# A change to a kernel

A Trainium2 kernel in raw Bass. Each change is traced through the code before it is run; then its result is given, and at the end why.

## The inputs

From the reference program:

~~~python
D_MODEL = 1024
BATCH = 1
SEQ = 128
DEPTH = 2
DEC_BATCH = 1
DEC_SEQ = 256
PAST_LEN = 128
GRID_W = 64
GDN_HEADS = 4
GDN_DK = 128
GDN_DV = 128
GDN_W = GDN_HEADS * GDN_DV
SHORT_CONV = 5
GDN_CHUNK = 64
GLA_HEADS = 4
GLA_DK = 64
GLA_DV = 128
GLA_KW = GLA_HEADS * GLA_DK
GLA_VW = GLA_HEADS * GLA_DV
GLA_RANK = 16
GLA_TAU = 16.0
GLA_CHUNK = 64
DIFF_HEADS = 4
DIFF_DH = 64
DIFF_VD = 2 * DIFF_DH
DIFF_QW = DIFF_HEADS * 2 * DIFF_DH
DIFF_VW = DIFF_HEADS * DIFF_VD
Q_BLOCK = 128
ROPE_THETA = 10000.0
MIX_W = 512
N_BRANCH = 3
N_EXPERTS = 16
N_GROUPS = 4
GROUP_SIZE = N_EXPERTS // N_GROUPS
TOP_K = 2
D_FF = 512
ALPHA = (2 * DEPTH) ** 0.25
BETA_INIT = (8 * DEPTH) ** -0.25
EPS = 1e-6
IN_SIZES = (3 * GDN_W, GDN_W, 2 * GDN_HEADS, 2 * GDN_HEADS,
            GLA_KW, GLA_KW, GLA_VW, GLA_VW, 2 * GLA_RANK,
            DIFF_QW, DIFF_QW, DIFF_VW, N_BRANCH * D_MODEL)
IN_SPLITS = tuple(sum(IN_SIZES[:i + 1]) for i in range(len(IN_SIZES) - 1))
D_IN = sum(IN_SIZES)
~~~

The reference program's inputs, by name, type and shape:

~~~text
x_prompt: float32 [1, 128, 1024]
x_sample: float32 [1, 256, 1024]
c: float32 [1, 1024]
state_gdn: float32 [1, 2, 2, 4, 128, 128]
state_gla: float32 [1, 2, 2, 4, 64, 128]
cache_k: float32 [1, 2, 128, 4, 128]
cache_v: float32 [1, 2, 128, 4, 128]
c_ctx: float32 [1024]
w_mod: float32 [2, 1024, 6144]
b_mod: float32 [2, 6144]
w_in: float32 [2, 1024, 8240]
gdn_conv: float32 [2, 5, 1536]
gdn_a_log: float32 [2, 2, 4]
gdn_dt_bias: float32 [2, 2, 4]
gdn_norm: float32 [2, 128]
gla_w_gate: float32 [2, 2, 16, 256]
gla_b_gate: float32 [2, 2, 256]
gla_norm: float32 [2, 128]
diff_lambda: float32 [2, 4, 64]
diff_norm: float32 [2, 128]
w_branch: float32 [2, 3, 512, 1024]
w_out: float32 [2, 1024, 1024]
ln_g: float32 [2, 2, 1024]
ln_b: float32 [2, 2, 1024]
router_w: float32 [1024, 16]
router_b: float32 [16]
exp_w_gate: float32 [2, 16, 1024, 512]
exp_w_up: float32 [2, 16, 1024, 512]
exp_w_down: float32 [2, 16, 512, 1024]
~~~

## The kernel

This version passes the check below. Parts that the changes do not touch are left out, as marked.

~~~python
from contextlib import ExitStack
import concourse.bass as bass
import numpy as np
from concourse import mybir
F32 = mybir.dt.float32
U32 = mybir.dt.uint32
ALU = mybir.AluOpType
ACT = mybir.ActivationFunctionType
AX = mybir.AxisListType
P = 128
D = 1024
KC = D // P
DEPTH = 2
SEQ, DEC = 128, 256
T = (SEQ + DEC) // P
TOK = T * P
# ... lines 17 to 25 left out
E = 16
NG = 4
ALPHA = (2 * DEPTH) ** 0.25
# ... lines 29 to 32 left out
CW = TOK + 2
COL = (0, SEQ + 2, SEQ + 2 + P)
IN_COL = dict(qkv=0, z=1536, ba=2048, gqk=2064, gv=2576, r=3088, lr=3600, dq=3632, dk=4144, dv=4656, merge=5168)
RING = 3
SLOTS = 64
MORE = TOK * 2 // SLOTS
JOBS = E + MORE + 2
PAIRS_MAX = (E + MORE) // 2
EP = E + 1
CHUNK_W = KC * W5
PAIRS = ((0, 0), (1, 2), (2, 1))
def lam_init(l):
    return 0.8 - 0.6 * float(np.exp(-0.3 * l))
def constants():
    k, i = np.arange(P)[:, None], np.arange(P)[None, :]
    same = (k // HALF) == (i // HALF)
    mats = dict(ident=k == i, tri0=k <= i, tri1=k >= i, ones=np.ones((P, P)))
    for n in range(LEVELS):
        b = 1 << n
        lower = (k // (2 * b) == i // (2 * b)) & (k // b % 2 == 0) & (i // b % 2 == 1)
        mats[f"level0_{n}"], mats[f"level1_{n}"] = lower, lower.T
    base = i // HALF * HALF
    for d in range(DIR):
        upto = lambda t: same & ((k <= t) if d == 0 else (k >= t))
        ref = base + (HALF // 2 if d == 0 else HALF // 2 - 1)
# ... lines 58 to 67 stand in the diff
    pos = np.arange(DEC)
    inv = np.float32(10000.0) ** (-np.arange(0, 32, 2, dtype=np.float32) / np.float32(32))
    rot = np.zeros((DEC, 2, 2, 2, 16), np.float32)
    for half, where in enumerate((pos // 64, pos % 64)):
        ang = where.astype(np.float32)[:, None] * inv[None, :]
        rot[:, 0, half] = np.cos(ang)[:, None, :]
        rot[:, 1, half, 0], rot[:, 1, half, 1] = -np.sin(ang), np.sin(ang)
    cols["rope"] = rot.reshape(2, P, 128).transpose(1, 0, 2).reshape(P, 256)
    at, where = 0, {}
    for n, m in cols.items():
        where[n] = (at, m.shape[1])
        at += m.shape[1]
    return np.ascontiguousarray(np.concatenate(list(cols.values()), axis=1), np.float32), where
def program(nc, a, consts, y_prompt, y_sample, new_gdn, new_gla, new_k, new_v):
    order, place, dense_end = [], {}, []
    _, cwhere = constants()
    with ExitStack() as ctx:
# ... lines 85 to 87 left out
        def sem(name):
            if name not in sems:
                sems[name] = ctx.enter_context(nc.semaphore(name))
            return sems[name]
        cst = sb("cst", sum(w for _, w in cwhere.values()))
        x = sb("x", T * D)
        xt = sb("xt", KC * TOK)
        ring = sb("ring", RING * CHUNK_W)
        gate = sb("gate", 2 * D)
        modt = sb("modt", DEPTH * 96)
        bcol = sb("bcol", DEPTH * 48)
        crow = sb("crow", P, 16)
        scol = sb("scol", KC * 32)
        mrow = sb("mrow", W5)
        router = sb("router", KC * E)
        rbias = sb("rbias", E)
        wsmall = sb("wsmall", DEPTH * KC * 48)
        convrow = sb("convrow", DEPTH * P, 12 * TAPS)
        convc = sb("convc", 12 * TAPS)
        par = sb("par", DEPTH * 656)
        wgate = sb("wgate", DEPTH * W5, 33)
        lrt = sb("lrt", TOK, 33)
# ... lines 110 to 113 left out
        otok = sb("otok", T * W5)
# ... lines 115 to 123 left out
        banks = [ctx.enter_context(nc.psum_tensor(f"bank{b}", [P, W5], F32)) for b in range(8)]
        bank_full = [sem(f"bank{b}_full") for b in range(8)]
        bank_free = [sem(f"bank{b}_free") for b in range(8)]
        slot_in = [sem(f"slot{s}_in") for s in range(RING)]
        def c(name, a0=None, a1=None):
            at, w = cwhere[name]
            return cst[:, at + (a0 or 0):at + (w if a1 is None else a1)]
        def fan(ap, n):
            return ap.unsqueeze(1).broadcast_to([ap.shape[0], n, ap.shape[-1]])
        def wide(ap, w):
            return ap.unsqueeze(2).broadcast_to([ap.shape[0], ap.shape[1], w])
        xv = x[:, :].rearrange("p (t d) -> p t d", t=T)
        xtv = xt[:, :].rearrange("p (k t) -> p k t", k=KC)
        gatev = gate[:, :].rearrange("p (c d) -> p c d", c=2)
        modv = modt[:, :].rearrange("p (l j c) -> p l j c", l=DEPTH, c=2)
        mod_bank = banks[7]
        qk = qkvp[:, :].rearrange("p (m w) -> p m w", m=12)
        ot = qkvp[:, 0:12 * TOK].rearrange("p (m t) -> p m t", m=12)
# ... lines 142 to 153 left out
        ov = otok[:, :].rearrange("p (t w) -> p t w", t=T)
        ring_in = [ring[:, s * CHUNK_W:(s + 1) * CHUNK_W].rearrange("p (k n) -> p k n", k=KC) for s in range(RING)]
        ring_dn = [ring[:, s * CHUNK_W:(s + 1) * CHUNK_W].rearrange("p (m n) -> p m n", m=4) for s in range(RING)]
        smv = wsmall[:, :].rearrange("p (l k n) -> p l k n", l=DEPTH, k=KC)
        rtv = router[:, :].rearrange("p (k e) -> p k e", k=KC)
# ... lines 159 to 163 left out
        jobs = ctx.enter_context(nc.sbuf_tensor("jobs", [1, 3 * JOBS + 1 + DEPTH], mybir.dt.int32))
        def col(at, n):
            return small[:, at:at + n]
        BETA, GG, GC, TOTC, EGC, ETOT, ETAIL, BEGC = (24 * n for n in range(8))
        AB, EXPA, LAM, LPROD, SS, RS, NM, SUMP, RP, ST, MV, RTR, GSEL, NMR = 192, 216, 224, 228, 360, 376, 392, 396, 400, 228, 428, 440, 1062, 1068
# ... lines 169 to 172 left out
        def take(pe, key):
            b = turn[0] % 7
            turn[0] += 1
            if filled[b]:
                pe.wait_ge(bank_free[b], filled[b])
            filled[b] += 1
            fills[key] = (b, filled[b], 0)
            return banks[b], bank_full[b]
        def full(eng, key, e=None):
            b, n, turn_ = fills[key]
            eng.wait_ge(bank_full[b], n if e is None else e * turn_ + n)
            return banks[b], bank_free[b]
        def drained(eng, key, e=None, back=0):
            b, n, turn_ = fills[key]
            eng.wait_ge(bank_free[b], n - back * turn_ if e is None else e * turn_ + (n - back * turn_))
        def arrived(eng, key, e=None):
            if key not in place:
                place[key] = len(order)
                order.append(key)
            n = place[key]
            first = 16 * (n // RING + 1)
            eng.wait_ge(slot_in[n % RING], first if e is None else e * 32 + first)
            return n % RING
        GD = dict(dt=0, a=1, lt=2, m=3, x=4, xt=5, y=6)
# ... lines 197 to 207 left out
        GL = dict(q_in=3, k_in=4, q_dec=5, k_tail=6)
# ... lines 209 to 229 left out
        EXPERT_BANKS = dict(out=(0, 1), gate=(2,), up=(3,), gather=(4, 5), turned=(6,), back=(7, 0, 1, 2, 3, 4),
# ... lines 231 to 241 left out
        def before_layer(eng, l):
# ... lines 243 to 245 left out
            return eng.value_load(jobs[0:1, BEFORE_AT + l:BEFORE_AT + l + 1], min_val=E // 2, max_val=l * PAIRS_MAX)
        def turns_of(eng, l):
            eng.wait_ge(sem("jobs_listed"), l + 1)
            return eng.value_load(jobs[0:1, TURNS_AT:TURNS_AT + 1], min_val=E // 2 - 1, max_val=PAIRS_MAX - 1)
# ... lines 250 to 258 left out
        chosen = col(RTR + 480, 48)
# ... lines 260 to 262 left out
        def branch_ot(act, l, br):
            for h in range(H):
                ps, free = full(act, ("ot", l, br, h))
                act.activation(ot[:, br * 4 + h, :], ps[:, 0:TOK], ACT.Copy).then_inc(free, 1)
        block = ctx.enter_context(nc.Block())
        def batch(l, p, d):
            return (l * 3 + p) * 2 + d
        @block.tensor
        def _(pe):
            pe.sem_inc(sem("expert_back_free"), len(EXPERT_BANKS["back"]))
            pe.wait_ge(sem("consts_in"), 16)
            pe.wait_ge(sem("cond_in"), 32)
            ps, ready = take(pe, "cond")
            pe.transpose(ps[:, 0:16], crow[0:16, :], c("ident")[0:16, 0:16]).then_inc(ready, 1)
            drained(pe, "cond")
            scv = scol[:, :].rearrange("p (k c) -> p k c", k=KC)
            def tokens_product(key, l, w_of, width=W5, scale_key=None):
                for t in range(T):
                    ps, ready = take(pe, (key, l, t))
                    for k in range(KC):
                        mm = pe.matmul(ps[:, 0:width], xtv[:, k, t * P:(t + 1) * P], w_of(k),
                                       start=(k == 0), stop=(k == KC - 1))
                    mm.then_inc(ready, 1)
            def transpose_x(l, which):
                for k in range(KC):
                    ps, ready = take(pe, ("xt", l, which, k))
                    for t in range(T):
                        if k == 0:
# ... lines 291 to 293 left out
                            elif t == 0:
                                pe.wait_ge(sem("x_in"), 32)
                        mm = pe.transpose(ps[:, t * P:(t + 1) * P], xv[:, t, k * P:(k + 1) * P], c("ident"))
                    mm.then_inc(ready, 1)
                drained(pe, ("xt", l, which, KC - 1))
            def finish_branch(l, br):
                pe.wait_ge(sem("branch_normed"), l * 3 + br + 1)
                for h in range(H):
                    ps, ready = take(pe, ("ot", l, br, h))
                    for t in range(T):
                        mm = pe.transpose(ps[:, t * P:(t + 1) * P], ov[:, t, h * P:(h + 1) * P], c("ident"))
                    mm.then_inc(ready, 1)
            def mod_rows(l, j):
                slot = arrived(pe, ("mod", l, j))
                ps, ready = take(pe, ("modrow", l, j))
                for k in range(KC):
                    part = k % 4 * 32
                    mm = pe.matmul(ps[part:part + 32, :], scv[:, k, :], ring_in[slot][:, k, :], start=(k < 4), stop=(k >= 4))
                mm.then_inc(ready, 1)
                chunk_end["mod", l, j] = ("modrow", l, j)
            def mod_columns(l, j):
                drained(pe, ("modrow", l, j))
                if j % 6 == 0 and l * 2 + j // 6:
# ... lines 317 to 325 stand in the diff
                    for cond in range(2):
                        ps, ready = take(pe, ("modg", l, which, half, cond))
                        for b in range(4):
                            i = 16 + 24 * which + half * 4 + b
                            mm = pe.matmul(ps[:, b * P:(b + 1) * P], modv[:, l, i, cond:cond + 1].broadcast_to([P, P]), c("ident"),
                                           start=True, stop=True)
                        mm.then_inc(ready, 1)
            ps, ready = take(pe, "mod_bias")
            pe.wait_ge(sem("mod_bias_in"), 16)
            pe.transpose(ps[:, 0:96], otok[0:96, 0:P], c("ident")[0:96, 0:96]).then_inc(ready, 1)
            for l in range(DEPTH):
                if l == 0:
# ... lines 338 to 343 stand in the diff
                transpose_x(l, 0)
                for m in range(12):
                    ps, ready = take(pe, ("qkv", l, m))
                    slot = arrived(pe, ("qkv", l, m // 4))
                    for k in range(KC):
                        mm = pe.matmul(ps[:, 0:TOK], ring_in[slot][:, k, m % 4 * P:(m % 4 + 1) * P],
# ... lines 350 to 371 stand in the diff
                for m in range(8):
                    ps, ready = take(pe, ("norm", l, m))
                    if m == 0:
                        pe.wait_ge(sem("norms_inverse"), l + 1)
                    pe.matmul(ps[:, 0:CW], c("ident")[0:8, m:m + 1].broadcast_to([8, P]), u_gdn[0:8, 1552:1552 + CW],
                              start=True, stop=True).then_inc(ready, 1)
# ... lines 378 to 387 left out
                for t in range(T):
                    for n, first in (("k", 4), ("v", 8)):
                        ps, ready = take(pe, (n + "tok", l, t))
                        for h in range(H):
                            mm = pe.transpose(ps[:, h * P:(h + 1) * P], qk[:, first + h, COL[t]:COL[t] + P],
                                              c("ident"))
# ... lines 394 to 398 left out
                for p, tiles in enumerate(PAIRS):
# ... lines 400 to 414 left out
                    for d, t in enumerate(tiles):
# ... lines 416 to 418 left out
                        for h in range(H):
                            mm = pe.transpose(ps[:, h * P:(h + 1) * P], gd(d, "xt", h), c("ident"))
                        mm.then_inc(ready, 1)
                    for v in range(1, LEVELS):
                        for d, t in enumerate(tiles):
# ... lines 424 to 426 left out
                            else:
                                ps, ready = take(pe, ("xt_new", n, v))
                                drained(pe, ("xy", n, v - 1))
                                for h in range(H):
                                    mm = pe.transpose(ps[:, h * P:(h + 1) * P], gd(d, "x", h), c("ident"))
# ... lines 432 to 481 left out
                for t in range(T):
                    ps, ready = take(pe, ("glog", l, t))
                    if t == 0:
                        drained(pe, ("lr", l))
# ... lines 486 to 491 left out
                for p, tiles in enumerate(PAIRS):
# ... lines 493 to 507 left out
                    for i, name in enumerate(("q_in", "k_in", "q_dec")):
                        ps, ready = take(pe, (name, l, p))
                        pe.wait_ge(sem("gla_decayed"), (l * 3 + p) * 4 + i + 1)
                        for d in range(DIR):
                            for hp in range(2):
                                at = (d * 2 + hp) * P
                                mm = pe.transpose(ps[:, at:at + P], gl(name)[:, at:at + P], c("ident"))
# ... lines 515 to 573 left out
                if l + 1 < DEPTH:
                    mod_rows(l + 1, 0)
                for t in range(T + 1):
# ... lines 577 to 583 left out
                    for h in range(H):
                        src = ckv[:, h * P:(h + 1) * P] if t == T else dkv[:, t, h * P:(h + 1) * P]
                        mm = pe.transpose(ps[:, h * P:(h + 1) * P], src, c("ident"))
                    mm.then_inc(ready, 1)
                for m in range(T * H + 3):
                    if m < T * H:
                        t, h = divmod(m, H)
                        if h == 0:
# ... lines 592 to 594 left out
                            for hh in range(H):
                                mm = pe.transpose(ps[:, hh * P:(hh + 1) * P], dqv[:, t, hh * P:(hh + 1) * P], c("ident"))
# ... lines 597 to 605 left out
                        if l + 1 < DEPTH and h == 1:
                            mod_columns(l + 1, t)
                            mod_rows(l + 1, t + 1)
                    if 2 <= m < T * H + 2:
# ... lines 610 to 613 left out
                        for i in range(len(tiles_k)):
                            mm = pe.transpose(ps[:, i * P:(i + 1) * P], dw(n % 2)[:, i * P:(i + 1) * P], c("ident"))
# ... lines 616 to 627 left out
                if l + 1 < DEPTH:
                    mod_columns(l + 1, 3)
                    mod_rows(l + 1, 4)
                for s in range(3):
                    for half in range(2):
# ... lines 633 to 635 left out
                        if s == half == 0:
                            finish_branch(l, 2)
                            if l + 1 < DEPTH:
                                mod_columns(l + 1, 4)
                                mod_rows(l + 1, 5)
                    if s == 0 and l + 1 < DEPTH:
# ... lines 642 to 653 left out
                for k in range(KC):
# ... lines 655 to 658 left out
                    for t in range(T):
                        mm = pe.transpose(ps[:, t * P:(t + 1) * P], mix[:, t, k * P:(k + 1) * P], c("ident"))
                    mm.then_inc(ready, 1)
                drained(pe, ("mixt", l, KC - 1))
                for half in range(2):
                    slot = arrived(pe, ("out", l, half))
                    tokens_product(("outl", half), l, lambda k: ring_in[slot][:, k, :])
# ... lines 666 to 684 stand in the diff
                for t in range(T):
                    for t2 in range(t + 1):
                        pe.matmul(ps[:, t * E:(t + 1) * E], c("tri0" if t2 == t else "ones"),
                                  chosen[:, t2 * E:(t2 + 1) * E], start=(t2 == 0), stop=(t2 == t))
                for t in range(T):
                    mm = pe.matmul(ps[:, T * E:(T + 1) * E], c("ones"), chosen[:, t * E:(t + 1) * E],
# ... lines 691 to 693 left out
                first_slot = dense_end[l] % RING
                for b in range(7):
                    pe.wait_ge(bank_free[b], filled[b])
                pe.wait_ge(sem("mod_out"), min(l * 2 + 3, DEPTH * 2))
                before = before_layer(pe, l)
                def chunk(q, j):
                    pe.wait_ge(sem(f"expert_chunk{j % RING}_in"), q * 64 + 32 * (j // RING + 1))
                    slot = (first_slot + j) % RING
# ... lines 702 to 711 left out
                def hidden(q, name, first_chunk):
                    ps = banks[EXPERT_BANKS[name][0]]
                    for part in range(2):
                        w = chunk(q, first_chunk + part)
                        for k in range(4):
                            for u in range(2):
                                at = (part * 4 + k) * P + u * SLOTS
                                mm = pe.matmul(ps[u * SLOTS:(u + 1) * SLOTS, :], xg[:, at:at + SLOTS], w[:, u, k, :],
                                               start=(part == k == 0), stop=(part == 1 and k == 3))
                        mm.then_inc(sem("expert_chunk_used") if part == 0 else sem(f"expert_{name}_full"), 1)
                def turned(q):
                    used(pe, "up", q)
                    ps = banks[EXPERT_BANKS["turned"][0]]
                    for m in range(4):
                        mm = pe.transpose(ps[:, m * P:(m + 1) * P], hact[:, m * P:(m + 1) * P], c("ident"))
                    mm.then_inc(sem("expert_turned_full"), 1)
                def choice(q):
                    pe.wait_ge(sem("hot_gated"), q + 1)
                    ps = banks[EXPERT_BANKS["choice"][0]]
                    for t in range(T):
                        mm = pe.transpose(ps[:, t * P:(t + 1) * P], hotg[:, t, :, :].rearrange("p u s -> p (u s)"), c("ident"))
# ... lines 733 to 784 left out
                    choice(n + 1)
                last = turns + before
                added(pe, last, 2)
                output(last)
                back(last, lambda k: added(pe, last, k))
                used(pe, "back", last, 2 * T - 1)
# ... lines 791 to 801 stand in the diff
                "mod": lambda l, j: rows(a["w_mod"][l])[:, :, j * W5:(j + 1) * W5],
                "qkv": lambda l, j: rows(a["w_in"][l])[:, :, j * W5:(j + 1) * W5],
                "merge": lambda l, j: rows(a["w_in"][l])[:, :, IN_COL["merge"] + j * W5:IN_COL["merge"] + (j + 1) * W5],
                "out": lambda l, j: rows(a["w_out"][l])[:, :, j * W5:(j + 1) * W5],
                "branch": lambda l, s: a["w_branch"][l, s].rearrange("(m p) n -> p m n", p=P),
            }
            for name in ("gqk", "gv", "z", "r", "dq", "dk", "dv"):
                source[name] = lambda l, j, name=name: rows(a["w_in"][l])[:, :, IN_COL[name]:IN_COL[name] + W5]
            def load(key):
                name, l, j = key
                slot = place[key] % RING
                sp.dma_start((ring_dn if name == "branch" else ring_in)[slot], source[name](l, j)).then_inc(slot_in[slot], 16)
            def load_pair(l, j, experts):
                slot = (dense_end[l] + j) % RING
                for u, e in enumerate(experts):
                    part = j % 2
                    if j < 4:
                        src = rows(a["exp_w_gate" if j < 2 else "exp_w_up"][l, e])[:, part * 4:(part + 1) * 4, :]
                    else:
                        src = rows(a["exp_w_down"][l, e])[:, :, part * W5:(part + 1) * W5]
                    at = slot * CHUNK_W + u * CHUNK_W // 2
                    sp.dma_start(ring[:, at:at + CHUNK_W // 2].rearrange("p (k n) -> p k n", k=4), src)\
                        .then_inc(sem(f"expert_chunk{j % RING}_in"), 16)
            def pair_used(j, q):
                if j == 0:
                    sp.wait_ge(sem("expert_up_full"), q + 1)
                elif j in (1, 2):
                    sp.wait_ge(sem("expert_out_full"), q * 2 + j)
                elif j == 4:
                    sp.wait_ge(sem("expert_gate_full"), q + 1)
                else:
                    sp.wait_ge(sem("expert_chunk_used"), q * 2 + (1 if j == 3 else 2))
            def reusable(n):
                full(sp, chunk_end[order[n]])
# ... lines 836 to 841 stand in the diff
                        reusable(n - RING)
                    load(order[n])
                for j in range(RING):
                    reusable(dense_end[l] - RING + j)
                    load_pair(l, j, (0, 1))
                before = before_layer(sp, l)
                for j in range(RING, 6):
                    pair_used(j, before)
                    load_pair(l, j, (0, 1))
                turns = turns_of(sp, l)
                with sp.Fori(0, turns) as i:
                    n = i + before
                    experts = [sp.value_load(jobs[0:1, bass.ds(i * 2 + (W_AT + 2 + u), 1)], min_val=0, max_val=E - 1)
                               for u in range(2)]
                    for j in range(6):
                        pair_used(j, n if j < RING else n + 1)
                        load_pair(l, j, experts)
                last = turns + before
            sp.wait_ge(sem("experts_done"), DEPTH)
        @block.gpsimd
        def _(pool):
# ... lines 863 to 867 left out
            for l in range(DEPTH):
                pin = sem(f"params{l}_in")
                pool.dma_start(smv[:, l, :, 0:16], a["w_in"][l, :, IN_COL["ba"]:IN_COL["ba"] + 16].rearrange("(k p) n -> p k n", p=P)).then_inc(pin, 16)
                pool.dma_start(smv[:, l, :, 16:48], a["w_in"][l, :, IN_COL["lr"]:IN_COL["lr"] + 32].rearrange("(k p) n -> p k n", p=P)).then_inc(pin, 16)
# ... lines 872 to 883 left out
            pool.dma_start(rtv, a["router_w"].rearrange("(k p) e -> p k e", p=P)).then_inc(sem("router_in"), 16)
            pool.dma_start(rbias[:, :], a["router_b"].partition_broadcast(P)).then_inc(sem("router_in"), 16)
            link(pool.memset(wgate[0:32, :], 0.0))
            for l in range(DEPTH):
# ... lines 888 to 895 left out
            for l in range(DEPTH):
# ... lines 897 to 915 left out
                def scale_gate(i):
                    name, v, at = (("z", zv, 16), ("r", rv, 144))[i]
                    if i == 0 and l == 0:
                        pool.wait_ge(sem("norms_in"), 16 * 3 * DEPTH)
# ... lines 920 to 930 left out
                for p, tiles in enumerate(PAIRS):
                    for d, t in enumerate(tiles):
# ... lines 933 to 943 left out
                        pool.tensor_tensor(gd(d, "m").rearrange("p (h i) -> p h i", h=H), fan(c("ident"), H),
# ... lines 945 to 992 left out
            pool.wait_ge(sem("x_ready"), DEPTH * 2 * T)
            pool.dma_start(y_prompt[0], xv[:, 0, :]).then_inc(sem("outputs"), 16)
            pool.dma_start(y_sample[0].rearrange("(t p) d -> p t d", p=P), xv[:, 1:3, :]).then_inc(sem("outputs"), 16)
            pool.wait_ge(sem("outputs"), 16 * (2 * DEPTH + 2))
            pool.wait_ge(sem("kv_out"), 32 * DEPTH)
            pool.wait_ge(sem("gla_out"), 64 * DEPTH)
        @block.scalar
        def _(act):
# ... lines 1001 to 1008 left out
            def centre(l, which):
# ... lines 1010 to 1012 left out
                for t in range(T):
                    act.activation(xv[:, t, :], xv[:, t, :], ACT.Identity, bias=col(NMR + t, 1), scale=col(RS + t, 1))\
                        .then_inc(sem("ln_centred"), 1)
            def gates_out(l, which):
# ... lines 1017 to 1019 left out
                    act.wait_ge(sem("x_ready"), l * 2 * T)
                for half in range(2):
                    for cond in range(2):
                        ps, free = full(act, ("modg", l, which, half, cond))
                        act.activation(gatev[:, cond, half * W5:(half + 1) * W5], ps[:, :], ACT.Copy).then_inc(free, 1)
            ps, free = full(act, "cond")
# ... lines 1026 to 1031 stand in the diff
            for l in range(DEPTH):
                if l == 0:
                    for j in range(6):
                        mod_rows_in(0, j)
                for m in range(12):
                    ps, free = full(act, ("qkv", l, m))
                    if m == 0:
                        if l:
                            act.wait_ge(sem("mixed"), l)
                        act.wait_ge(sem("pads"), l + 1)
                    act.activation(qk[:, m, 2:2 + SEQ], ps[:, 0:SEQ], ACT.Copy)
                    act.activation(qk[:, m, 4 + SEQ:4 + TOK], ps[:, SEQ:TOK], ACT.Copy).then_inc(free, 1)
                    if m > 1:
# ... lines 1045 to 1050 stand in the diff
                act.activation(col(AB, 24).rearrange("p (t c) -> p t c", t=T), bav[:, :, 8:16], ACT.Copy).then_inc(free, 1)
                ps, free = full(act, ("lr", l))
                act.activation(lrt[0:32, :], ps[0:32, 0:TOK], ACT.Copy).then_inc(free, 1)
                act.wait_ge(sem("decay_in"), l + 1)
                link(act.activation(col(GC, 24), col(AB, 24), ACT.Abs))
                link(act.activation(col(GC, 24), col(GC, 24), ACT.Exp, scale=-1.0))
# ... lines 1057 to 1068 left out
                for t in range(T):
                    for n, v in (("k", ktok), ("v", vtok)):
                        ps, free = full(act, (n + "tok", l, t))
                        act.activation(v[:, t, :], ps[:, :], ACT.Copy).then_inc(free, 1)
                for p, tiles in enumerate(PAIRS):
# ... lines 1074 to 1078 left out
                    for d in range(DIR):
                        ps, free = full(act, ("x0", batch(l, p, d)))
                        act.activation(gd(d, "x"), ps[:, :], ACT.Copy).then_inc(free, 1)
                    for v in range(1, LEVELS):
                        for d in range(DIR):
                            ps, free = full(act, ("y", batch(l, p, d), v))
                            act.activation(gd(d, "y"), ps[:, :], ACT.Copy).then_inc(free, 1)
# ... lines 1086 to 1088 left out
                for t in range(T):
                    ps, free = full(act, ("gqk", l, t))
                    act.activation(gqkv[:, t, 0:256], ps[:, 0:256], ACT.Copy, scale=GLA_DK ** -0.5)
                    act.activation(gqkv[:, t, 256:512], ps[:, 256:512], ACT.Copy).then_inc(free, 1)
                for t in range(T):
                    ps, free = full(act, ("gv", l, t))
                    act.activation(gvv[:, t, :], ps[:, :], ACT.Copy).then_inc(free, 1)
# ... lines 1096 to 1105 left out
                for p in range(3):
# ... lines 1107 to 1121 left out
                    for hh in range(2):
                        ins = act.activation(gl_qz[hh * 64:hh * 64 + 64, hh * W5:(hh + 1) * W5], ps[hh * 64:hh * 64 + 64, :], ACT.Copy)
                    ins.then_inc(free, 1)
                    ps, free = full(act, ("k_in", l, p))
                    act.activation(gl_k, ps[:, :], ACT.Copy).then_inc(free, 1)
                    ps, free = full(act, ("q_dec", l, p))
                    act.activation(gl_dec, ps[:, :], ACT.Copy).then_inc(free, 1)
# ... lines 1129 to 1131 left out
                for name, v in (("dq", dqv), ("dk", dkv), ("dv", dvv)):
                    for t in range(T):
                        ps, free = full(act, (name, l, t))
                        act.activation(v[:, t, :], ps[:, :], ACT.Copy).then_inc(free, 1)
                if l + 1 < DEPTH:
# ... lines 1137 to 1139 left out
                for t in range(T + 1):
                    ps, free = full(act, ("kt", l, t))
                    act.activation(dk_all[:, :, t * P:(t + 1) * P], ps[:, :].rearrange("p (h i) -> p h i", h=H), ACT.Copy).then_inc(free, 1)
                for m in range(T * H + 2):
                    if m < T * H:
                        t, h = divmod(m, H)
                        n = l * T * H + m
                        if h == 0:
# ... lines 1148 to 1152 left out
                            for s in range(2):
                                ins = act.activation(u_att[s * 64:s * 64 + 64, s * W5:(s + 1) * W5], ps[s * 64:s * 64 + 64, :], ACT.Copy)
# ... lines 1155 to 1163 left out
                        if l + 1 < DEPTH and h == 1:
                            mod_rows_in(l + 1, t + 1)
                    if m > 1:
# ... lines 1167 to 1171 left out
                        act.activation(dwt(n % 2)[:, 0:nk], ps[:, 0:nk], ACT.Copy).then_inc(free, 1)
                if l + 1 < DEPTH:
# ... lines 1174 to 1176 left out
                for s in range(3):
                    for half in range(2):
                        for t in range(T):
# ... lines 1180 to 1183 left out
                                drained(act, ("branch", l, s - 1, T - 1, 1))
                            act.activation(mg[:, t, half * W5:(half + 1) * W5], ps[:, :], ACT.Sigmoid).then_inc(free, 1)
                        if s == half == 0 and l + 1 < DEPTH:
                            mod_rows_in(l + 1, 5)
                for k in range(KC):
                    ps, free = full(act, ("mixt", l, k))
# ... lines 1190 to 1201 stand in the diff
                        ps, free = made(act, "gather", q + l, half)
                        act.activation(xg[:, half * W5:(half + 1) * W5], ps[:, :], ACT.Copy).then_inc(free, 1)
                def gate_silu(q):
                    ps, free = made(act, "gate", q)
                    act.activation(ag, ps[:, :], ACT.Silu).then_inc(free, 1)
                def turned_in(q):
                    ps, free = made(act, "turned", q)
                    act.activation(ht, ps[:, :], ACT.Copy).then_inc(free, 1)
                def choice_in(q):
                    ps, free = made(act, "choice", q)
                    act.activation(hott, ps[:, 0:TOK], ACT.Copy).then_inc(free, 1)
                def output_in(q):
                    for half in range(2):
                        ps, free = made(act, "out", q, half)
                        act.activation(oe[:, half * W5:(half + 1) * W5], ps[:, :], ACT.Copy).then_inc(free, 1)
# ... lines 1217 to 1232 left out
        def _(dve):
# ... lines 1234 to 1238 left out
            def statistics(t, half):
                ins = dve.bn_stats(col(ST + t * 12 + half * 6, 6), xv[:, t, half * W5:(half + 1) * W5])
                link(ins)
            def layer_norm(l, which):
# ... lines 1243 to 1252 left out
                def weight(t):
                    dve.wait_ge(sem("ln_centred"), n * T + t + 1)
                    dve.tensor_tensor(xv[:, t, :], xv[:, t, :], lnp[:, 0:D], ALU.mult).then_inc(sem("ln_weighted"), 1)
                def bias(t):
                    dve.wait_ge(sem("ln_weighted"), n * T + t + 1)
                    dve.tensor_tensor(xv[:, t, :], xv[:, t, :], lnp[:, D:2 * D], ALU.add).then_inc(sem("x_ready"), 1)
# ... lines 1259 to 1263 left out
            def modulate(l, which):
                shift, scale = (0, 8) if which == 0 else (24, 32)
                dve.wait_ge(sem("mod_out"), l * 2 + which + 1)
                for k in range(KC):
                    ps, free = full(dve, ("xt", l, which, k))
                    dve.tensor_scalar(xtv[:, k, 0:SEQ], ps[:, 0:SEQ], modv[:, l, scale + k, 0:1], modv[:, l, shift + k, 0:1],
                                      ALU.mult, ALU.add)
                    dve.tensor_scalar(xtv[:, k, SEQ:], ps[:, SEQ:TOK], modv[:, l, scale + k, 1:2], modv[:, l, shift + k, 1:2],
                                      ALU.mult, ALU.add).then_inc(free, 1)
            def finish(l, br):
                o12 = otok[:, :].rearrange("p (n w) -> p n w", w=P)
                sq = (u_gdn, u_gla, u_att)[br][:, 0:T * W5]
                link(dve.tensor_tensor(sq, otok[:, :], otok[:, :], ALU.mult))
# ... lines 1277 to 1288 left out
            def mod_out(l, which):
                dve.wait_ge(sem("mod_done"), l * 2 + which + 1)
                at = l * 48 + which * 24
                dve.tensor_tensor(modt[:, 2 * at:2 * at + 48].rearrange("p (i c) -> p i c", c=2),
                                  mod_bank[:, 2 * at:2 * at + 48].rearrange("p (i c) -> p i c", c=2),
                                  wide(bcol[:, at:at + 24], 2), ALU.add).then_inc(sem("mod_out"), 1)
            dve.memset(scol[:, :], 0.0).then_inc(sem("condition_padded"), 1)
            ps, free = full(dve, "mod_bias")
            dve.tensor_copy(bcol[:, :], ps[:, 0:96]).then_inc(free, 1)
            drained(dve, "mod_bias")
            for at in (8, 32, 56, 80):
                link(dve.tensor_scalar(bcol[:, at:at + 8], bcol[:, at:at + 8], 1.0, None, ALU.add))
            dve.memset(col(1010, 1), EPS).then_inc(sem("eps_set"), 1)
# ... lines 1302 to 1307 stand in the diff
                modulate(l, 0)
                for m in range(12):
                    tmp = conv_out(m)
                    drained(dve, ("qkv", l, m))
                    if m > 1:
                        dve.wait_ge(sem("silu_done"), l * 12 + m - 1)
# ... lines 1314 to 1320 left out
                drained(dve, ("ba", l))
# ... lines 1322 to 1345 left out
                for p, tiles in enumerate(PAIRS):
# ... lines 1347 to 1363 left out
                    for d, t in enumerate(tiles):
                        n = batch(l, p, d)
                        dve.wait_ge(sem("level_part"), level_count(l, p, d, 0))
                        dve.tensor_tensor(h4(gd(d, "xt")), fan(c("ident"), H), h4(gd(d, "m")), ALU.subtract).then_inc(sem("inv_start"), 1)
# ... lines 1368 to 1443 left out
                for p, tiles in enumerate(PAIRS):
                    for name, src, key in (("q_in", 0, "gla_rel"), ("k_in", 256, "gla_rel"), ("q_dec", 0, "gla_sum"), ("k_tail", 256, "gla_tail")):
                        drained(dve, (key, l, p))
# ... lines 1447 to 1508 left out
                mod_out(l, 1)
# ... lines 1510 to 1546 left out
                for s in range(3):
                    for t in range(T):
                        for half in range(2):
# ... lines 1550 to 1555 left out
                            else:
                                dve.tensor_tensor(tmp, mg[:, t, cut], ps[:, :], ALU.mult).then_inc(free, 1)
                                drained(dve, ("branch", l, s, t, half))
                                ins = dve.tensor_tensor(mix[:, t, cut], mix[:, t, cut], tmp, ALU.add)
                                if s == 2 and t == T - 1 and half == 1:
                                    ins.then_inc(sem("mixed"), 1)
                                else:
# ... lines 1563 to 1568 stand in the diff
                        cut = slice(half * W5, (half + 1) * W5)
                        ps, free = full(dve, (("outl", half), l, t))
                        dve.tensor_tensor(tmp, gatev[:, min(t, 1), cut], ps[:, :], ALU.mult).then_inc(free, 1)
                        drained(dve, (("outl", half), l, t))
                        link(dve.scalar_tensor_tensor(out=xv[:, t, cut], in0=xv[:, t, cut], scalar=ALPHA, in1=tmp, op0=ALU.mult, op1=ALU.add))
                        statistics(t, half)
                layer_norm(l, 0)
                modulate(l, 1)
                sc, bi, cm, eq, rk, gs, gr = (RTR + at for at in (0, 48, 96, 288, 480, 528, 540))
                drained(dve, ("router", l))
# ... lines 1579 to 1590 left out
                    link(dve.tensor_tensor(b3, b3, fan(c("before"), n), ALU.mult))
# ... lines 1592 to 1608 left out
                link(dve.tensor_tensor(gates[:, :, 0:E], col(sc, 48).rearrange("p (t e) -> p t e", t=T), wide(col(RS, T), E), ALU.mult))
# ... lines 1610 to 1614 left out
                link(dve.tensor_scalar(places[:, :, 0:E], col(bi, 48).rearrange("p (t e) -> p t e", t=T), -1.0, None, ALU.add))
                num, mor, inc = (small[0:1, RTR + at:RTR + at + E] for at in (0, 16, 32))
# ... lines 1617 to 1645 left out
                for s in range(2, TOK // SLOTS):
                    link(dve.scalar_tensor_tensor(out=mor, in0=num, scalar=float(SLOTS * s), in1=mor, op0=ALU.is_gt, op1=ALU.add))
                link(dve.tensor_tensor_scan(inc, c("ones")[0:1, 0:E], mor, 0.0, ALU.mult, ALU.add))
                nj = JOBS - E
                ja = otok[0:1, 2 * W5:2 * W5 + nj * E].rearrange("p (j e) -> p j e", j=nj)
                je, jc = (otok[0:1, 2 * W5 + at:2 * W5 + at + nj] for at in (nj * E, nj * (E + 1)))
                idx = c("slots")[0:1, 0:nj]
                link(dve.tensor_tensor(ja, fan(inc, nj), wide(idx, E), ALU.is_le))
# ... lines 1654 to 1658 left out
                link(dve.tensor_scalar(jc, jc, float(TOK - SLOTS), 0.0, ALU.min, ALU.max))
                pairs, total = otok[0:1, 2 * W5 + nj * (E + 2):2 * W5 + nj * (E + 3)], small[0:1, 1060:1061]
                link(dve.tensor_scalar(pairs, idx, 2.0, None, ALU.mult))
                link(dve.tensor_tensor(pairs, pairs, inc[:, E - 1:E].broadcast_to([1, nj]), ALU.is_lt))
# ... lines 1663 to 1665 left out
                for at in (W_AT, X_AT):
                    link(dve.tensor_copy(jobs[0:1, at:at + E], c("slots")[0:1, 0:E]))
                link(dve.tensor_scalar(jobs[0:1, S_AT:S_AT + E], c("slots")[0:1, 0:E], 0.0, None, ALU.mult))
                link(dve.tensor_copy(jobs[0:1, X_AT + E:X_AT + JOBS], je))
                link(dve.tensor_scalar(je, je, float(E - 1), None, ALU.min))
                link(dve.tensor_copy(jobs[0:1, W_AT + E:W_AT + JOBS], je))
                link(dve.tensor_copy(jobs[0:1, S_AT + E:S_AT + JOBS], jc))
                if l == 0:
                    link(dve.tensor_scalar(total, num[:, 0:1], float(E // 2), None, ALU.add))
                else:
                    link(dve.tensor_tensor(total, total, num[:, 0:1], ALU.add))
                    link(dve.tensor_scalar(total, total, float(E // 2), None, ALU.add))
                if l + 1 < DEPTH:
                    link(dve.tensor_copy(jobs[0:1, BEFORE_AT + l + 1:BEFORE_AT + l + 2], total))
                dve.tensor_scalar(jobs[0:1, TURNS_AT:TURNS_AT + 1], num[:, 0:1], float(E // 2 - 1), None, ALU.add)\
# ... lines 1681 to 1686 left out
                with dve.Fori(0, turns) as i:
# ... lines 1688 to 1691 left out
                    experts, firsts = ([dve.value_load(jobs[0:1, bass.ds(i * 2 + (at + 4 + u), 1)], min_val=0, max_val=top)
                                        for u in range(2)] for at, top in ((X_AT, E), (S_AT, TOK - SLOTS)))
# ... lines 1694 to 1701 left out
                for t in range(T):
                    link(dve.tensor_tensor(yacc[:, t, :], yacc[:, t, :], gatev[:, min(t, 1), :], ALU.mult))
                    link(dve.scalar_tensor_tensor(out=xv[:, t, :], in0=xv[:, t, :], scalar=ALPHA, in1=yacc[:, t, :], op0=ALU.mult, op1=ALU.add))
# ... lines 1705 to 1707 left out
_INS = ["x_prompt", "x_sample", "c", "state_gdn", "state_gla", "cache_k", "cache_v", "c_ctx", "w_mod", "b_mod", "w_in",
        "gdn_conv", "gdn_a_log", "gdn_dt_bias", "gdn_norm", "gla_w_gate", "gla_b_gate", "gla_norm", "diff_lambda",
        "diff_norm", "w_branch", "w_out", "ln_g", "ln_b", "router_w", "router_b", "exp_w_gate", "exp_w_up", "exp_w_down"]
_OUTS = [("y_prompt", (1, SEQ, D)), ("y_sample", (1, DEC, D)), ("new_gdn", (1, DEPTH, 2, H, P, P)),
         ("new_gla", (1, DEPTH, 2, H, GLA_DK, P)), ("new_k", (1, DEPTH, SEQ, H, P)), ("new_v", (1, DEPTH, SEQ, H, P))]
def kernel(**inputs):
# ... lines 1714 to 1720 left out
    dram = {n: nc.dram_tensor(n, v.shape, _mybir.dt.from_np(v.dtype), kind="ExternalInput").ap() for n, v in arrays.items()}
    outs = [nc.dram_tensor(n, shape, F32, kind="ExternalOutput").ap() for n, shape in _OUTS]
# ... lines 1723 to 1725 left out
~~~

## The check

Each version is built for the chip and then run in the instruction-level simulator with its race detector on. The run must end, and the outputs must be finite and agree with the reference within bounds. A version can fail by a data race, a semaphore race, a deadlock, NaN or inf, wrong values, a read of memory that it has not written, or a refusal by the build. The simulator fills memory that was never written with NaN and refuses most reads of bytes that still belong to an earlier tile.

## Change 1, to the kernel above

~~~diff
--- before.py
+++ after.py
@@ -58,10 +58,11 @@
         mats[f"sum{d}"] = upto(i)
         mats[f"rel{d}"] = upto(i).astype(float) - upto(ref).astype(float)
         mats[f"tail{d}"] = same.astype(float) - upto(i).astype(float)
-    cols = {n: np.asarray(m, np.float32) for n, m in mats.items()}
+    cols = dict(ident=np.asarray(mats.pop("ident"), np.float32),
+                fold=(k % 32 == np.arange(32)[None, :]).astype(np.float32))
+    cols.update({n: np.asarray(m, np.float32) for n, m in mats.items()})
     cols["slots"] = np.broadcast_to(np.arange(TOK, dtype=np.float32)[None, :], (P, TOK))
     cols["unit"] = np.broadcast_to(np.arange(15)[None, :] == 7, (P, 15)).astype(np.float32)
-    cols["mod_sum"] = (np.arange(P)[:, None] % 32 == np.arange(2)[None, :]).astype(np.float32)
     cols["chunks"] = (k // HALF == np.arange(2)[None, :]).astype(np.float32)
     e, f = np.arange(4)[:, None], np.arange(4)[None, :]
     cols["before"] = np.broadcast_to((f < e).astype(np.float32).reshape(1, 16), (P, 16))
@@ -317,9 +318,23 @@
                     pe.wait_ge(sem("mod_out"), l * 2 + j // 6)
                 for b in range(4):
                     at = (l * 48 + j * 4 + b) * 2
-                    mm = pe.matmul(mod_bank[:, at:at + 2], mrow[:, b * P:(b + 1) * P], c("mod_sum"), start=True, stop=True)
+                    mm = pe.matmul(mod_bank[:, at:at + 2], mrow[:, b * P:(b + 1) * P], c("fold", 0, 2), start=True, stop=True)
                 if j % 6 == 5:
                     mm.then_inc(sem("mod_done"), 1)
+            def narrow_rows(ps, cleared, w_of):
+                if cleared:
+                    pe.wait_ge(sem("narrow_cleared"), cleared)
+                for k in range(KC):
+                    w = w_of(k)
+                    part = k % 4 * 32
+                    mm = pe.matmul(ps[part:part + w.shape[-1], 0:TOK], w, xtv[:, k, :], start=(k < 4), stop=(k >= 4))
+                return mm
+            def fold_tokens(key, copied):
+                ps, ready = take(pe, key)
+                pe.wait_ge(sem("narrow_copied"), copied)
+                for t in range(T):
+                    mm = pe.matmul(ps[:, t * E:(t + 1) * E], otok[:, t * P:(t + 1) * P], c("fold", 0, E), start=True, stop=True)
+                mm.then_inc(ready, 1)
             def gate_rows(l, which):
                 pe.wait_ge(sem("mod_out"), l * 2 + which + 1)
                 for half in range(2):
@@ -338,6 +353,8 @@
                     for j in range(6):
                         mod_rows(0, j)
                         mod_columns(0, j)
+                if l == 0:
+                    pe.wait_ge(sem("consts_in"), 32)
                 pe.wait_ge(sem(f"params{l}_in"), 16 * 7)
                 ps, ready = take(pe, ("taps", l))
                 pe.transpose(ps[:, 0:60], convrow[:, l * P:(l + 1) * P], c("ident")[0:60, 0:60]).then_inc(ready, 1)
@@ -350,22 +367,18 @@
                                        xtv[:, k, :], start=(k == 0), stop=(k == KC - 1))
                     mm.then_inc(ready, 1)
                     chunk_end["qkv", l, m // 4] = ("qkv", l, m)
-                ps, ready = take(pe, ("ba", l))
-                for t in range(T):
-                    for k in range(KC):
-                        mm = pe.matmul(ps[:, t * 16:(t + 1) * 16], xtv[:, k, t * P:(t + 1) * P],
-                                       smv[:, l, k, 0:16], start=(k == 0), stop=(k == KC - 1))
-                mm.then_inc(ready, 1)
-                ps, ready = take(pe, ("lr", l))
-                for k in range(KC):
-                    mm = pe.matmul(ps[0:32, 0:TOK], smv[:, l, k, 16:48], xtv[:, k, :],
-                                   start=(k == 0), stop=(k == KC - 1))
-                mm.then_inc(ready, 1)
+                narrow_rows(mod_bank, l * 2 + 1, lambda k: smv[:, l, k, 0:16]).then_inc(sem("narrow_rows"), 1)
+                ps, ready = take(pe, ("lr_rows", l))
+                narrow_rows(ps, None, lambda k: smv[:, l, k, 16:48]).then_inc(ready, 1)
                 ps, ready = take(pe, ("ss", l))
                 for m in range(8):
                     pe.wait_ge(sem("squares"), l * 8 + m + 1)
                     pe.matmul(ps[0:8, 0:CW], c("unit", 7 - m, 15 - m), square(m), start=(m == 0), stop=(m == 7))\
                         .then_inc(ready if m == 7 else sem("squares_summed"), 1)
+                fold_tokens(("ba", l), l * 2 + 1)
+                ps, ready = take(pe, ("lr", l))
+                drained(pe, ("lr_rows", l))
+                pe.matmul(ps[0:32, 0:TOK], c("fold"), otok[:, TOK:2 * TOK], start=True, stop=True).then_inc(ready, 1)
                 slot = arrived(pe, ("z", l, 0))
                 tokens_product("z", l, lambda k: ring_in[slot][:, k, :])
                 chunk_end["z", l, 0] = ("z", l, T - 1)
@@ -666,19 +679,16 @@
                     chunk_end["out", l, half] = (("outl", half), l, T - 1)
                 gate_rows(l, 1)
                 transpose_x(l, 1)
-                ps, ready = take(pe, ("router", l))
                 pe.wait_ge(sem("router_in"), 32)
-                for t in range(T):
-                    for k in range(KC):
-                        mm = pe.matmul(ps[:, t * E:(t + 1) * E], xtv[:, k, t * P:(t + 1) * P], rtv[:, k, :],
-                                       start=(k == 0), stop=(k == KC - 1))
-                mm.then_inc(ready, 1)
+                narrow_rows(mod_bank, l * 2 + 2, lambda k: rtv[:, k, :]).then_inc(sem("narrow_rows"), 1)
                 for t in range(T):
                     for half in range(2):
                         ps, ready = take(pe, ("htok", l, t, half))
                         for k in range(4):
                             mm = pe.transpose(ps[:, k * P:(k + 1) * P], xtv[:, half * 4 + k, t * P:(t + 1) * P], c("ident"))
                         mm.then_inc(ready, 1)
+                    if t == 0:
+                        fold_tokens(("router", l), l * 2 + 2)
                 drained(pe, ("htok", l, T - 1, 1))
                 ps, ready = take(pe, ("places", l))
                 pe.wait_ge(sem("chosen"), l + 1)
@@ -791,11 +801,9 @@
                 pe.sem_inc(sem("experts_done"), 1)
         @block.sync
         def _(sp):
-            sp.dma_start(cst[:, :], consts).then_inc(sem("consts_in"), 16)
+            sp.dma_start(cst[:, 0:P + 32], consts[:, 0:P + 32]).then_inc(sem("consts_in"), 16)
             sp.dma_start(crow[0:8, :], a["c_ctx"].rearrange("(k p) -> k p", p=P)).then_inc(sem("cond_in"), 16)
             sp.dma_start(crow[8:16, :], a["c"].rearrange("b (k p) -> (b k) p", p=P)).then_inc(sem("cond_in"), 16)
-            sp.dma_start(xv[:, 0, :], a["x_prompt"][0]).then_inc(sem("x_in"), 16)
-            sp.dma_start(xv[:, 1:3, :], a["x_sample"][0].rearrange("(t p) d -> p t d", p=P)).then_inc(sem("x_in"), 16)
             sp.dma_start(otok[0:96, 0:P], a["b_mod"].rearrange("l (j p) -> (l j) p", p=P)).then_inc(sem("mod_bias_in"), 16)
             rows = lambda w: w.rearrange("(k p) n -> p k n", p=P)
             source = {
@@ -836,6 +844,10 @@
             for l in range(DEPTH):
                 first = dense_end[l - 1] if l else 0
                 for n in range(first, dense_end[l]):
+                    if l == 0 and n == RING:
+                        sp.dma_start(cst[:, P + 32:], consts[:, P + 32:]).then_inc(sem("consts_in"), 16)
+                        sp.dma_start(xv[:, 0, :], a["x_prompt"][0]).then_inc(sem("x_in"), 16)
+                        sp.dma_start(xv[:, 1:3, :], a["x_sample"][0].rearrange("(t p) d -> p t d", p=P)).then_inc(sem("x_in"), 16)
                     if l and n < first + RING:
                         pair_used(n - first, last)
                     elif n >= RING:
@@ -1026,6 +1038,9 @@
             act.wait_ge(sem("condition_padded"), 1)
             act.activation(scol[:, :].rearrange("p (k c) -> p k c", k=KC)[:, :, 0:2], ps[:, 0:16].rearrange("p (c k) -> p k c", c=2),
                            ACT.Silu).then_inc(free, 1)
+            def narrow_in(n):
+                act.wait_ge(sem("narrow_rows"), n)
+                act.activation(otok[:, 0:TOK], mod_bank[:, 0:TOK], ACT.Copy).then_inc(sem("narrow_copied"), 1)
             def mod_rows_in(l, j):
                 ps, free = full(act, ("modrow", l, j))
                 act.activation(mrow[:, :], ps[:, :], ACT.Copy).then_inc(free, 1)
@@ -1045,6 +1060,9 @@
                         silu(act, l, m - 2)
                 silu(act, l, 10)
                 silu(act, l, 11)
+                narrow_in(l * 2 + 1)
+                ps, free = full(act, ("lr_rows", l))
+                act.activation(otok[:, TOK:2 * TOK], ps[:, 0:TOK], ACT.Copy).then_inc(free, 1)
                 ps, free = full(act, ("ba", l))
                 bav = ps[:, 0:48].rearrange("p (t c) -> p t c", t=T)
                 act.activation(col(BETA, 24).rearrange("p (t c) -> p t c", t=T), bav[:, :, 0:8], ACT.Sigmoid)
@@ -1190,12 +1208,14 @@
                     act.activation(xtv[:, k, :], ps[:, 0:TOK], ACT.Copy).then_inc(free, 1)
                 gates_out(l, 1)
                 centre(l, 0)
-                ps, free = full(act, ("router", l))
-                act.activation(col(RTR, 48), ps[:, 0:48], ACT.Sigmoid).then_inc(free, 1)
+                narrow_in(l * 2 + 2)
                 for t in range(T):
                     for half in range(2):
                         ps, free = full(act, ("htok", l, t, half))
                         act.activation(htok[:, t, half * W5:(half + 1) * W5], ps[:, :], ACT.Copy).then_inc(free, 1)
+                    if t == 0:
+                        ps, free = full(act, ("router", l))
+                        act.activation(col(RTR, 48), ps[:, 0:48], ACT.Sigmoid).then_inc(free, 1)
                 before = before_layer(act, l)
                 def tokens_in(q):
                     for half in range(2):
@@ -1302,6 +1322,8 @@
             for l in range(DEPTH):
                 if l == 0:
                     mod_out(0, 0)
+                    dve.wait_ge(sem("mod_out"), 1)
+                dve.memset(mod_bank[:, 0:TOK], 0.0).then_inc(sem("narrow_cleared"), 1)
                 ps, free = full(dve, ("taps", l))
                 dve.tensor_copy(convc[:, :], ps[:, 0:60]).then_inc(free, 1)
                 drained(dve, ("taps", l))
@@ -1563,6 +1585,8 @@
                                     link(ins)
                 if l + 1 < DEPTH:
                     mod_out(l + 1, 0)
+                dve.wait_ge(sem("mod_out"), min(l * 2 + 3, DEPTH * 2))
+                dve.memset(mod_bank[:, 0:TOK], 0.0).then_inc(sem("narrow_cleared"), 1)
                 drained(dve, ("modg", l, 0, 1, 1))
                 for half in range(2):
                     for t in range(T):
~~~

### Trace

1. Hunks in order.
   - `constants()`: `cols` starts with ident (columns 0–127) and fold (128–159). `mod_sum` is dropped.
   - `mod_columns` uses `c("fold", 0, 2)`. `narrow_rows` and `fold_tokens` are added; they touch bank 7, `otok` and the semaphores `narrow_cleared`, `narrow_rows` and `narrow_copied`.
   - The tensor engine gains `wait_ge(consts_in, 32)` at l == 0.
   - ba, lr and router become row products plus a fold, with a new key `lr_rows`.
   - sync: the first constants DMA shrinks to 160 columns. The remaining constants and x are issued at n == RING.
   - scalar: `narrow_in`, a copy of `lr_rows`, and the router read moved after htok t = 0.
   - vector: two memsets of `mod_bank[:, 0:TOK]` per layer.

2. Fold values. `fold[k, j]` is 1 where k % 32 == j. `c("fold", 0, 2)` gives the 128×2 matrix that `mod_sum` held. For ba, `otok[:, t*P:(t+1)*P]` is [128 rows, 128 tokens] and the rhs is [128, 16], so the output is [128, 16] at `t*16`. It sums rows j, 32+j, 64+j and 96+j, as ba and router need. For lr, lhsT is `c("fold")` [128, 32] and rhs is `otok[:, TOK:2*TOK]` [128, 384], giving [32, 384]. Shapes and values match the removed products.

3. PSUM groups of `narrow_rows`. k = 0..3 start at partitions 0, 32, 64 and 96; k = 4..7 add to the same quadrants. The Trainium skill's PSUM page bounds a `first_mm` clear by the bank and the quadrants written, so k = 1 does not clear k = 0's bits. All eight products take K = 128, so no two row tiles are involved. For lr the width is 32 and all 128 partitions are filled. For ba and router it is 16: does the scalar copy of all 128 partitions read unwritten rows? Rows 16–31 of each quadrant come from the vector memset over columns 0..383, in fp32, which is legal. Covered, and finite.

4. Memsets against other bank 7 users.
   - Layer 0, first: `mod_out(0, 0)` then `wait_ge(mod_out, 1)`, so the read is over. The tensor engine does not touch the bank until `wait_ge(narrow_cleared, 1)`.
   - Layer 0, second: `min(3, 4) = 3` covers `mod_out(1, 0)`, whose input `mod_done` follows all of layer 1's first six column groups. Then `narrow_cleared` reaches 2.
   - Layer 1, first: experts used bank 7 through `back=(7, 0, ...)`. The vector engine's consumption is in omitted lines, with `layer_norm(l, 1)` presumably after it. The count 3 gates the tensor engine.
   - Layer 1, last: wait 4, count 4, matching `l * 2 + 2`.
   Nothing printed breaks here.

5. Copy out and reuse. The scalar waits `narrow_rows` = 1, 2, 3, 4, and each fold waits `narrow_copied` at the same number. Each increment follows the previous fold, so each wait has one supplier. Later `mod_columns(0, 6)` is issued after `fold_tokens`, which has waited for the copy. Bank 7 is not overwritten under the scalar read.

6. `otok` lifetimes. The bias transpose reads `otok[0:96, 0:P]` before `narrow_rows` in tensor order; matmuls complete in program order, so `narrow_rows` >= 1 covers that read. 384 + 384 columns fit in 1536. `finish_branch(l, 2)` reads `ov` before the router product. The definition of `tmp` is omitted; its printed uses precede `modulate(l, 1)`, hence the router fold.

7. Could moving ba behind ss make a cycle? The tensor engine waits `squares` up to l*8 + 8 before it folds ba, and the scalar waits for ba before the omitted lines 1057 to 1068. The producer of `squares` is not printed, so no cycle can be shown. `lr_rows`, ss, ba and lr take successive banks; their earlier holders are qkv outputs freed during the conv loop. For router, the orders agree: narrow copy, htok (0,0), htok (0,1), router.

8. Removed waits. Router's old `take` went with its block, while `router_in` 32 stays in front of the new product. x still has `x_in` 32, at the first transpose. The tensor engine's first uses of tri and unit matrices follow `consts_in` 32. Before that it uses only ident and fold, inside columns 0:160.

9. Does the deferred x and constants load stall? At n = 3 the sync engine issues it before `reusable(0)`, so nothing blocks it. The tensor engine's early mod work needs chunks 0, 1, 2 and then 3, which `reusable` releases. No cycle.

10. The same hunk again, for the semaphore itself. Two DMAs now increment `consts_in`:
    `sp.dma_start(cst[:, 0:P + 32], ...).then_inc(sem("consts_in"), 16)` and
    `sp.dma_start(cst[:, P + 32:], ...).then_inc(sem("consts_in"), 16)`.
    The tensor engine opens with `pe.wait_ge(sem("consts_in"), 16)`. Is the second DMA held until that wait has passed? On sync: constants part one, two cond DMAs, the bias DMA, then n = 0: `load`; n = 1: `load`; n = 2: `load`. None has a wait, since `elif n >= RING` is false. At n = 3 the `if l == 0 and n == RING` block issues part two, and only afterwards does `reusable(0)` wait on the tensor engine. So both DMAs may be in flight together.

11. Consequence. The Trainium skill's DMA page says a DMA's increment comes in parts from up to 16 engines finishing independently, that issue order on one queue does not fix completion order, and that with two in-flight DMAs on one semaphore a wait for the first 16 can pass before the first has landed. Here 9 from part one and 7 from part two meet the wait at 16. The tensor engine could then transpose with partly loaded ident. The other wait, 32, is the full total and is sound. `cond_in` and `x_in` are waited at their totals, and `slot_in` reloads stand behind `reusable`, so this is the one place of that form among the printed lines.

12. Weighing. The new arithmetic, bank 7 clears and `otok` reuse hold on the printed lines. The step 10 fault exists on every build: increments from different DMAs can meet the wait at 16, and no line orders the second after it. It is at the very start, ahead of anything in the tensor engine's omitted lines. The possible early read of `cst` follows from it, so a semaphore race is the forecast first report. The remaining doubt is whether the detector treats two DMAs on one queue as ordered.

Verdict before the run: it fails with a semaphore race (chance of passing: 14 in 100).

### Result

The version failed with a semaphore race.

~~~text
SemaphoreRace: SP (I-5867) increments semaphore 120:consts_in from 16 to 32 and is not ordered after PE (I-54)'s wait for it >= 16, which can be met by SP (I-5860) (incremented it to 16) and also by this update: on hardware the wait may pass after either.
~~~

## Trying a fix

Steps 10 and 11 found this fault. SP (I-5867) is the part-two constants DMA, SP (I-5860) part one, and PE (I-54) the opening wait for `consts_in` (semaphore 120) at 16. Part two needs its own semaphore, with the later wait moved there at 16.

~~~diff
--- before.py
+++ after.py
@@ -355,5 +355,5 @@
                         mod_columns(0, j)
                 if l == 0:
-                    pe.wait_ge(sem("consts_in"), 32)
+                    pe.wait_ge(sem("consts_rest_in"), 16)
                 pe.wait_ge(sem(f"params{l}_in"), 16 * 7)
                 ps, ready = take(pe, ("taps", l))
@@ -846,5 +846,5 @@
                 for n in range(first, dense_end[l]):
                     if l == 0 and n == RING:
-                        sp.dma_start(cst[:, P + 32:], consts[:, P + 32:]).then_inc(sem("consts_in"), 16)
+                        sp.dma_start(cst[:, P + 32:], consts[:, P + 32:]).then_inc(sem("consts_rest_in"), 16)
                         sp.dma_start(xv[:, 0, :], a["x_prompt"][0]).then_inc(sem("x_in"), 16)
                         sp.dma_start(xv[:, 1:3, :], a["x_sample"][0].rearrange("(t p) d -> p t d", p=P)).then_inc(sem("x_in"), 16)
~~~

`consts_in` now has one increment, to 16, and `consts_rest_in` one, so each wait has a single supplier and the split load keeps its order. One semaphore is added. The remaining risk is hidden: a left-out line on another engine may read later constants behind only `consts_in` at 16, or the new bank 7 and `otok` reuse may race with left-out work. The printed lines order both, so a pass is more likely. Chance of passing: 77 in 100.

The patched version passed the check.

The run confirms that the race is gone, and the check reports no second fault; the patched version was not run on a chip. The patch cures the fault: it adds no wait and keeps the split load, at the price of one semaphore.

The forecast's "The printed lines order both" is too strong: the vector engine's reads of the experts' bank 7 results and the definition of `tmp` are left out, and so are lines in which another engine could read later constants.

## Why change 1 failed

A wait for at least a count that DMA increments make up is safe from an increment that it did not count only if that increment is ordered after the wait, or after the increments that the wait counted. The message states the first half; the Trainium skill's DMA page gives the reason, since each DMA's 16 arrives in pieces from engines that finish independently.

Before the change one DMA brought all of `cst`, so 16 was the whole count.

By that page the wait at 16 can pass on a chip before all of part one has landed. The read of a partly loaded `ident` in step 11 is not shown, though: the wait for `cond_in` at 32 stands before the first read of `ident`, and the wait for `mod_bias_in` at 16 before the later reads of `ident` and `fold`. Their DMAs are issued after part one, and the page has each engine's increment land only after that engine's earlier writes. Not run on a chip.

The trace in hindsight. The verdict before the run was right. Step 10 decided it, by walking sync from the first DMA to the one at n == RING and finding no wait between them.

One clause of step 11 is too broad: it puts all `slot_in` reloads behind `reusable`, but layer 1's first three dense loads stand behind `pair_used(n - first, last)`; the verdict does not rest on it. Step 5's "Later `mod_columns(0, 6)` is issued after `fold_tokens`" names a call in no printed line, so it rests on left-out code. Step 4 guesses at `layer_norm(l, 1)` and rests on left-out lines for the vector engine's use of the experts' results; steps 6 and 7 stop at the unseen `tmp` and producer of `squares`.

The message settles step 12's doubt: that SP issued both DMAs did not order the second after the wait or after the first one's increments. The patched version's pass shows that the unseen parts raised no other report.

To carry over. When a change splits one DMA into two on the same semaphore, check each wait below the new total: unless the second DMA is ordered after that wait, or after the increments that it counts, pieces of both can meet it.
